# A change to a kernel

A Trainium2 kernel in raw Bass. Each change is traced through the code before it is run; then its result is given, and at the end why.

## The inputs

From the reference program:

~~~python
D_MODEL = 1024
BATCH = 1
SEQ = 512
DEPTH = 1
D_BRANCH = 512
N_BRANCHES = 3
EPS = 1e-6
GMLP_CHUNK = 128
GMLP_GROUPS = 4
GMLP_GDIM = D_BRANCH // GMLP_GROUPS
GLA_HEADS = 4
GLA_DK = D_BRANCH // 2 // GLA_HEADS
GLA_DV = D_BRANCH // GLA_HEADS
GLA_GATE_RANK = 16
GLA_GATE_TAU = 16.0
GLA_CHUNK = 64
DSA_HEADS = 4
DSA_HDIM = D_BRANCH // DSA_HEADS
DSA_IDX_HEADS = 4
DSA_IDX_DIM = 64
DSA_QBLOCK = 128
DSA_TOPK_MAX = 256
N_BUCKETS = 32
MAX_DISTANCE = 128
N_GROUPS = 4
EXPERTS_PER_GROUP = 4
N_EXPERTS = N_GROUPS * EXPERTS_PER_GROUP
D_EXPERT = 256
TOPK_IN_GROUP = 2
IN_SIZES = (
    D_BRANCH, D_BRANCH,
    GLA_HEADS * GLA_DK, GLA_HEADS * GLA_DK,
    GLA_HEADS * GLA_DV, GLA_HEADS * GLA_DV,
    GLA_GATE_RANK,
    DSA_HEADS * DSA_HDIM, DSA_HEADS * DSA_HDIM, DSA_HEADS * DSA_HDIM,
    DSA_IDX_HEADS * DSA_IDX_DIM, DSA_IDX_DIM, DSA_IDX_HEADS,
    N_BRANCHES * D_MODEL,
)
N_IN = sum(IN_SIZES)
N_META = 16
BLOCK_Q = 128
META_PAD = BLOCK_Q - N_META
def setup_inputs(seed=0):
    out = dict(first_inputs(seed))
    for name, value in second_inputs(seed + 1).items():
        if name != "x":
            out[name + "_2"] = value
    return out
def setup_inputs(seed=0):
    import zlib
    import numpy as np
    out = dict(_drawn_inputs(seed))
    spreads = {}
    factors = {'gmlp_ln_g': 4.503,
     'gmlp_ln_b': 22.964,
     'gmlp_b_s': 2.959,
     'gla_b_gate': 6.052,
     'gla_norm_g': 3.163,
     'dsa_qnorm_g': 8.0,
     'dsa_knorm_g': 8.0,
     'b_branch_gate': 4.775,
     'b_group': 51.369,
     'b_router': 44.499,
     'b_forget_2': 4.888,
     'g_ffn2_post_2': 3.684,
     'rel_bias': 4.629}
    for name, (base, spread) in spreads.items():
        noise = np.random.default_rng([zlib.crc32(name.encode()), seed]).standard_normal(out[name].shape)
        drawn = base * np.exp(spread * noise) if base else spread * noise
        out[name] = __import__('jax').numpy.asarray(drawn.astype(out[name].dtype))
    for name, factor in factors.items():
        out[name] = (out[name] * factor).astype(out[name].dtype)
    return out
~~~

## The kernel

This version passes the check below. Parts that the changes do not touch are left out, as marked.

~~~python
from contextlib import ExitStack
import numpy as np
import concourse.bass as bass
from concourse import mybir
F32 = mybir.dt.float32
F32R = mybir.dt.float32r
ALU = mybir.AluOpType
ACT = mybir.ActivationFunctionType
AX = mybir.AxisListType.X
P = 128
D = 1024
SQ_OWN = 3
KT = D // P
SEQ = 512
META = 16
TALL = SEQ + META
NTOK = SEQ // P
DB = 512
BT = DB // P
EPS = 1e-6
RING = 3
CH = 2048
# ... lines 23 to 33 left out
CHUNK = 64
# ... lines 35 to 39 left out
(Q2, K2, V2, F2, CB2, CC2, CI2, GA2, GC2) = np.cumsum([0, 512, 512, 512, 8, 512, 512, 512, 1024]).tolist()
# ... lines 41 to 50 left out
CONV_ROW = 48
# ... lines 52 to 57 left out
class PsumWalk:
# ... lines 59 to 61 left out
        self.more = 0
    def claim(self):
        if self.g >= SLOTS:
            self.eng.wait_ge(self.free[self.g % SLOTS], self.g // SLOTS + self.more)
# ... lines 66 to 69 left out
    def arrive(self):
        self.eng.wait_ge(self.ready[self.g % SLOTS], self.g // SLOTS + 1 + self.more)
        return self.g % SLOTS
    def release(self, ins):
        ins.then_inc(self.free[self.g % SLOTS], 1)
        self.g += 1
    def skip(self, n=1):
        self.g += n
    def wait_released(self, g):
        self.eng.wait_ge(self.free[g % SLOTS], g // SLOTS + 1 + self.more)
    def wait_made(self, g):
        self.eng.wait_ge(self.ready[g % SLOTS], g // SLOTS + 1 + self.more)
class Link:
    def __init__(self, eng, sem):
        self.eng, self.sem, self.n, self.more = eng, sem, 0, 0
    def mark(self, ins):
        self.n += 1
        ins.then_inc(self.sem, 1)
        return self.n
    def wait(self, n=None):
        self.eng.wait_ge(self.sem, (self.n if n is None else n) + self.more)
    def __call__(self, ins):
        self.mark(ins)
        self.wait()
# ... lines 94 to 97 left out
def build(nc, a, one_hot, out):
    with ExitStack() as ctx:
        BASE = 1280
        names = {}
        def at(name, off, shape, dt=F32):
            names[name] = off
            return nc.alloc_sbuf_tensor_at(name, [P] + list(shape), dt, offset=off)
        def sem(name):
            return ctx.enter_context(nc.semaphore(name))
        PS = ctx.enter_context(nc.psum_tensor("PS", [P, SLOTS, 2, 512], F32))
        B = BASE
        w_raw = at("w_raw", B, [RING, CH])
        w_lo = at("w_lo", B, [RING, CH], F32R); B += RING * CH * 4
        w_hi = at("w_hi", B, [RING, CH], F32R); B += RING * CH * 4
# ... lines 112 to 121 left out
        outside = at("outside", B, [P]); B += 512
        C1 = at("C1", B, [P]); B += 512
# ... lines 124 to 132 stand in the diff
        c_act = at("c_act", B, [KT]); B += 32
        iw = at("iw", B, [NTOK, 4]); B += 64
        b_fox = at("b_fox", B, [8]); B += 32
        relb = at("relb", B, [4]); B += 32
        eps = at("eps", B, [8]); B += 32
# ... lines 138 to 151 left out
        def ar(name, off, shape, dt=F32):
            assert off + int(np.prod(shape)) * 4 <= room, (name, off, room)
            return at(name, A0 + off, shape, dt)
# ... lines 155 to 203 left out
        kk = ar("kk", 12288, [2, SEQ])
        kkT = ar("kkT", 49152, [2, NTOK, P])
# ... lines 206 to 211 stand in the diff
        mt1 = ar("mt1", 73728, [2, SEQ])
        yacc = ar("yacc", 0, [KT, TALL])
# ... lines 214 to 218 left out
        TML = ar("TML", 16384, [NTOK, KT, P], F32R)
# ... lines 220 to 241 left out
        m_raw, m_lo, m_hi = [], [], []
        for x, off in enumerate([BASE + 16384 * q for q in range(3)] + [A0 + 81920, A0 + 49152, A0 + 16384]):
# ... lines 244 to 270 stand in the diff
        free = [sem(f"psum_free{s}") for s in range(SLOTS)]
        w_in_sem = [sem(f"chunk_landed{s}") for s in range(RING)]
        hi_done = sem("chunk_hi_done")
        split = sem("chunk_split")
        begun = sem("chunk_begun")
# ... lines 276 to 309 left out
        gla_act = sem("exp_done")
        exp_arg = sem("exp_argument_ready")
        negF_ready = sem("forget_sums_ready")
# ... lines 313 to 318 left out
        yh_ready = sem("y_hi_ready")
# ... lines 320 to 352 left out
        P1 = [("fm", D_IQ), ("tm", A_V), ("tm", A_V + 256), ("fm", A_U), ("fm", A_U + 256),
              ("tm", G_V), ("tm", G_V + 256), ("fm", G_Q), ("fm", G_K), ("fm", G_R), ("fm", G_R + 256),
              ("fm", D_Q), ("fm", D_Q + 256), ("fm", D_K), ("fm", D_K + 256), ("tm", D_V), ("tm", D_V + 256)]
# ... lines 356 to 358 left out
        MOD_PE = (1, 3, 5)
        MODS_AT = [2] + [1] * 14 + [0] * 2
# ... lines 361 to 371 stand in the diff
        block = ctx.enter_context(nc.Block())
        def mod_dve(n):
# ... lines 374 to 380 left out
        def _(sp):
            count = [0, 0]
# ... lines 383 to 389 stand in the diff
            def cols(name, c0):
                load(wk(name)[:, :, c0:c0 + 256], KT, 256)
            def load_mod(n):
                if 4 <= n < MOD1 and n - 4 not in MOD_PE:
                    sp.wait_ge(mod_used, mod_dve(n - 4) + 1)
                elif 4 <= n < MOD1:
                    g = MOD_TILE + n - 4
                    sp.wait_ge(ready[g % SLOTS], g // SLOTS + 1)
                elif n >= MOD1 + 2:
                    sp.wait_ge(mod_used, mod_dve(n - 2) + 1)
                dst, landed, _ = mod_slot(n)
                sp.dma_start(dst, wk("w_mod")[:, :, 256 * n:256 * n + 256]).then_inc(landed, 16)
            def row(name, r, n, tile, src=None):
                s = src if src is not None else a[name].rearrange("a (r n) -> (a r) n", n=P)
# ... lines 404 to 421 left out
            sp.dma_start(meta_sb[0:META, :], a["meta_tokens_2"]).then_inc(oh_in, 16)
# ... lines 423 to 433 left out
            sp.dma_start(b_fox[0:8, 0:1], a["b_forget_2"].rearrange("a h -> h a")).then_inc(small_in, 16)
# ... lines 435 to 453 left out
            sp.dma_start(ln_rows[:, 0, :], a["gmlp_ln_g"][0:1, :].to_broadcast([P, DB])).then_inc(gm_in, 16)
            sp.dma_start(ln_rows[:, 1, :], a["gmlp_ln_b"][0:1, :].to_broadcast([P, DB])).then_inc(gm_in, 16)
# ... lines 456 to 537 left out
        def _(pool):
# ... lines 539 to 541 left out
            pool.memset(eps[:, 0:1], EPS).then_inc(consts, 1)
            pool.memset(eps[:, 1:2], 1.0).then_inc(consts, 1)
            pool.wait_ge(consts, 5)
            pool.affine_select(out=ident[:, :], in_=ident[:, :], compare_op=ALU.not_equal, fill=1.0, base=0,
                               pattern=[[-1, P]], channel_multiplier=1).then_inc(consts, 1)
            pool.affine_select(out=tri[:, :], in_=ones[:, :], compare_op=ALU.is_ge, fill=0.0, base=0,
                               pattern=[[1, P]], channel_multiplier=-1).then_inc(consts, 1)
# ... lines 549 to 556 stand in the diff
            assert RING * (rounds + 1) == BEFORE_MOE
            with pool.Fori(0, rounds) as i:
                for s in range(RING):
                    split_chunk(RING + s, s, i)
# ... lines 561 to 565 left out
            rounds = (NCHUNK - BEFORE_MOE) // RING
            with pool.Fori(0, rounds) as i:
                for s in range(RING):
                    split_chunk(BEFORE_MOE + s, s, i)
            for c in range(BEFORE_MOE + RING * rounds, NCHUNK):
                split_chunk(c, c % RING)
        @block.tensor
        def _(pe):
            W = PsumWalk(pe, ready, free)
            mm = nc.tensor.matmul
            cur = {"c": 0, "more": 0}
            def begin_chunk():
                c = cur["c"]
# ... lines 579 to 584 stand in the diff
                if cur["fresh"]:
                    ins.then_inc(begun, 1)
                    cur["fresh"] = False
# ... lines 588 to 592 left out
                return ins
            def outs_of(s, T):
                return [(PS[:, s, b, 0:n], slice(c0, c0 + n)) for b, (c0, n) in enumerate(halves(T))]
# ... lines 596 to 602 stand in the diff
                        cs = slice(P * m, P * m + P)
                        if cur["h"] is not None and m == 0:
                            pe.wait_ge(hl_ready, cur["h"] + k + 1)
                        ins = three(outs_of(s, T), (hi[:, k, cs], lo[:, k, cs]), (rh(k), rl_(k)), k == 0, k == nk - 1)
# ... lines 607 to 609 left out
                cur["h"] = None
            def h_operands(t0_, T):
                return (lambda k: HH[:, k, t0_:t0_ + T]), (lambda k: HL[:, k, t0_:t0_ + T])
# ... lines 613 to 619 stand in the diff
                        for n, (l, r) in enumerate(((HH, hi), (HH, lo), (HL, hi))):
                            ins = product(PS[0:tn, s, 0, 0:256], l[:, k, t_0:t_0 + tn], r[:, k, :],
# ... lines 622 to 625 left out
            hcount = {"sq": 0, "sum": 0, "hl": 0, "hsq": 0, "mod": 0, "rs": 0}
            cur["h"] = None
# ... lines 628 to 649 left out
            def spread_root(T):
                hcount["rs"] += 1
                pe.wait_ge(rs_ready, hcount["rs"])
# ... lines 653 to 754 left out
            def head_norms(n):
# ... lines 756 to 764 left out
                pe.wait_ge(rs_ready, hcount["rs"])
# ... lines 766 to 846 left out
            def merge(n_br, yh, yl, t0_):
                rh_, rl_ = h_operands(t0_, SEQ)
                for mq in range(2):
                    c0, g0 = cur["c"], W.g
                    def body(n, n_static):
                        for _ in range(2):
                            fm_chunk(KT, 2, rh_, rl_, SEQ)
                        if n_static is not None:
                            if mq == 0 and n_static == 0:
                                ycount["yl"] += BT * n_br
                                pe.wait_ge(yl_ready, ycount["yl"])
                        fm_chunk(BT, 4, lambda k: yk(yh, n, k), lambda k: yk(yl, n, k), SEQ)
                    def yk(y, n, k):
                        if isinstance(n, int):
                            return y[:, BT * n + k, :]
                        return y[:, bass.ds(n * BT + k, 1), :].rearrange("p a n -> p (a n)")
                    body(0, 0)
                    with pe.Fori(0, n_br - 1) as i:
                        cur["c"], W.g = c0 + 3, g0 + 8
                        cur["more"], W.more = i * 3, i * 2
                        body(i + 1, None)
                    cur["c"], W.g = c0 + 3 * n_br, g0 + 8 * n_br
                    cur["more"], W.more = 0, 0
# ... lines 870 to 933 left out
            def gate_up_half(u, half):
# ... lines 935 to 945 left out
                lo = m_lo[x][:, :].rearrange("p (g k f) -> p g k f", g=2, k=4)
# ... lines 947 to 991 left out
            def swiglu(units, T, t0_):
# ... lines 993 to 997 left out
                def down(n, par, more=0):
                    pe.wait_ge(moe_act, base + n + 1 + more)
# ... lines 1000 to 1058 left out
            def fox_transposes(x):
                m, i = FOX[x]
                pe.wait_ge(pn2_ready, x + 1)
                for part in range(1 if i < NTOK - 1 else 2):
                    s = W.claim()
                    for e in range(2) if i < NTOK - 1 else (part,):
                        src = pr2[:, x % 3, e, :]
# ... lines 1066 to 1091 left out
            at_step = {"n": 0}
            def fox_step():
                n = at_step["n"]
                at_step["n"] += 1
                if n == 8:
                    for g in range(1, 5):
                        W.wait_released(W.g - g)
                if n < len(FOX):
                    fox_logits(*FOX[n])
                if 0 <= n - 2 < len(FOX):
                    fox_transposes(n - 2)
                if 0 <= n - 4 < len(FOX) and FOX[n - 4][1] % 2 == 1:
                    fox_values(n - 4)
            for n_p, (kind, c0) in enumerate(P2):
# ... lines 1106 to 1114 left out
                if n_p == FOX_FROM:
                    W.wait_released(W.g - 1)
                    pe.wait_ge(negF_ready, 1)
# ... lines 1118 to 1142 left out
        def _(act):
# ... lines 1144 to 1147 left out
            def ps(s, T=SEQ):
                return PS[:, s, 0, 0:T] if T <= 512 else PS[:, s, 0:2, 0:T // 2]
            def sv(ap, T):
                return ap if T <= 512 else ap.rearrange("p (b n) -> p b n", b=2)
# ... lines 1152 to 1158 left out
            def norm(T, src, shift=None, split=True, tiles=True):
                for k in range(KT):
# ... lines 1161 to 1165 left out
                    af(Hf[:, k, 0:T], src(k), ACT.Square).then_inc(sq_ready, 1)
# ... lines 1167 to 1170 left out
            def shift_and_split(T, shift=None):
                for k in range(KT):
# ... lines 1173 to 1179 left out
                    af(HH[:, k, 0:T], Hf[:, k, 0:T], ACT.Copy).then_inc(hh_ready, 1)
            hi = {"c": 0, "rounds": 0}
            def next_hi():
                c = hi["c"]
                if c >= NCHUNK:
                    return
                rounds = hi["rounds"]
                act.wait_ge(w_in_sem[c % RING], 16 * (c // RING + 1) + rounds * 16)
                if c >= RING:
                    act.wait_ge(begun, c - 1 + rounds * RING)
                af(w_hi[:, c % RING, :], w_raw[:, c % RING, :], ACT.Copy).then_inc(hi_done, 1)
                hi["c"] += 1
# ... lines 1192 to 1215 left out
            def tm(dst, c0, func=ACT.Copy):
                for t in range(NTOK):
                    evac(dst[:, t, c0:c0 + 256], func, src=lambda s: PS[:, s, 0, 0:256])
            def fm(dst, m0, func=ACT.Copy):
# ... lines 1220 to 1227 left out
            for n, (_, c0) in enumerate(P1):
                if n == n_p1 - 1:
                    evac(wsT[:, :, :], src=lambda s: PS[:, s, 0, :].rearrange("p (g t) -> p g t", g=4))
                    act.wait_ge(var_ready, 1)
                    af(rstd[:, :], mv[:, :, 1], ACT.Sqrt, bias=eps[:, 0:1]).then_inc(std_ready, 1)
# ... lines 1233 to 1286 left out
            L.wait()
            for j in range(2):
                L.mark(af((t0, t1)[j][:, :], (t0, t1)[j][:, :], ACT.Exp, scale=-1.0))
            L.wait()
            for j in range(2):
                af((t0, t1)[j][:, :], (t0, t1)[j][:, :], ACT.Ln, bias=eps[:, 1:2]).then_inc(gla_act, 1)
            seq = 0
            for j in range(2):
                for _ in range(7):
                    seq += 1
                    act.wait_ge(exp_arg, seq)
# ... lines 1298 to 1303 left out
                    af(bb, bb, ACT.Exp, scale=1.0 / 16).then_inc(gla_act, 1)
# ... lines 1305 to 1307 left out
            act.wait_ge(exp_arg, seq + 1)
            af(ebl[:, :, :], ebl[:, :, :], ACT.Exp, scale=1.0 / 16).then_inc(gla_act, 1)
            W.skip(7)
            for h in range(4):
                evac(og[:, h, :].rearrange("p (c b t) -> p b c t", b=2, t=CHUNK),
                     src=lambda s: PS[:, s, :, 0:SEQ // 2].rearrange("p b (c t) -> p b c t", t=CHUNK))
            head_norms(4)
            def merge(srcs, yh, sg_, n_br, bias):
                n_["ysrc"] += 1
                act.wait_ge(y_src, n_["ysrc"])
                for n, y in enumerate(srcs):
                    af(yh[:, n, :], y, ACT.Copy).then_inc(yh_ready, 1)
                for mq in range(2):
                    g0 = W.g
                    def body(n):
                        for m in range(4):
                            if m % 2 == 0:
                                next_hi()
                            if not (mq == 0 and isinstance(n, int)):
                                W.wait_released(g_base[0] - 4 + m)
                            k = {} if bias is None else {"bias": bias(n, 4 * mq + m)}
                            evac(sg_[:, m, :], ACT.Sigmoid, **k)
                        next_hi()
                        W.skip(4)
                    g_base = [g0]
                    c0 = hi["c"]
                    if mq == 0:
                        act.wait_ge(yl_ready, n_["yl"])
                    body(0)
                    with act.Fori(0, n_br - 1) as i:
                        W.g = g0 + 8
                        g_base[0] = g0 + 8
                        W.more = i * 2
                        hi["c"], hi["rounds"] = c0 + 3, i
                        body(i + 1)
                    W.more = 0
                    hi["c"], hi["rounds"] = c0 + 3 * n_br, 0
                    W.g = g0 + 8 * n_br
            def merged_split():
                n_["merged"] += 1
                act.wait_ge(merged_ready, n_["merged"])
                for k in range(KT):
                    af(HH[:, k, 0:SEQ], Hf[:, k, 0:SEQ], ACT.Copy).then_inc(hh_ready, 1)
# ... lines 1351 to 1364 left out
            for k in range(KT):
# ... lines 1366 to 1370 left out
                af(Hf[:, k, 0:SEQ], Hf[:, k, 0:SEQ], ACT.Identity, bias=modc[:, 24 + k:25 + k]).then_inc(h2_ready, 1)
            def expert_hi(c):
                x = c % M_SLOTS
                act.wait_ge(m_landed[x], 32 * (c // M_SLOTS + 1))
                af(m_hi[x][:, :], m_raw[x][:, :], ACT.Copy).then_inc(m_hi_done, 1)
            evac(rrow[0:20, :], src=lambda s: PS[0:20, s, 0, :])
            for t in range(NTOK):
# ... lines 1378 to 1381 left out
                af(TMH[:, t, :, :].rearrange("p k (m a) -> p m a k", a=16),
                   PS[:, s, :, :].rearrange("p b (m a k) -> p (b m) a k", a=16, k=KT), ACT.Copy).then_inc(tmh_ready, 1)
# ... lines 1384 to 1386 left out
            for k in range(KT):
# ... lines 1388 to 1391 left out
                act.sem_inc(xs_hi, 1)
                W.skip(1)
                if k == 1:
                    act.wait_ge(ex_ready, 1)
                    L(af(rt[:, 0, :, :], rt[:, 0, :, :], ACT.Exp))
                    af(rt[:, 15, :, 0:1], rt[:, 15, :, 0:1], ACT.Exp).then_inc(ex_done, 1)
            act.wait_ge(sched_ready, 1)
            def block_hi(blk):
                j = act.value_load(sched[0:1, 0, blk:blk + 1], min_val=0, max_val=NTOK - 1)
                af(XBH[:, blk % 2, :, :].rearrange("p k n -> p (k n)"),
                   XSH[:, bass.ds(j, 1), :, :].rearrange("p j k n -> p (j k n)"), ACT.Copy).then_inc(xb_hi, 1)
# ... lines 1403 to 1409 left out
            def act_rows(u):
# ... lines 1411 to 1413 left out
                af(m_aT[:, :, :].rearrange("p k n -> p (k n)"), PS[:, 1, u % 2, 0:256], ACT.Copy).then_inc(at_ready, 1)
# ... lines 1415 to 1418 left out
            for n in range(UNITS):
# ... lines 1420 to 1428 left out
                if n % N_GRP == 0 and n // N_GRP >= N_GRP:
                    sorted_y = n // N_GRP - N_GRP
                    act.wait_ge(y_added, sorted_y + N_GRP)
                    af(YSH[:, sorted_y, :], ysort[:, sorted_y, :], ACT.Copy).then_inc(ysh_ready, 1)
            act.wait_ge(y_added, BLOCKS)
            af(YSH[:, NTOK - 1, :], ysort[:, NTOK - 1, :], ACT.Copy).then_inc(ysh_ready, 1)
# ... lines 1435 to 1437 left out
            def swiglu(units, T, last=False):
# ... lines 1439 to 1453 left out
                with act.Fori(0, pairs) as i:
                    W.g, W.more = g0, i * 6
                    hi["c"], hi["rounds"] = c0, i * 2
                    for _ in range(2):
                        gates(True)
                        next_hi()
                        W.skip(KT)
                W.g, W.more = g0 + 24 * pairs, 0
                hi["c"], hi["rounds"] = c0 + 6 * pairs, 0
                for n in range(2 * pairs, units):
                    if n + 1 < units:
                        gates(True)
                    next_hi()
                    W.skip(KT)
            norm(TALL, every)
# ... lines 1469 to 1492 stand in the diff
                act.wait_ge(max_ready, x + 1)
                for e in range(2):
                    if e == 0 or i == NTOK - 1:
                        s = W.arrive()
                    src = PS[:, s, e, 0:n_all] if i < NTOK - 1 else PS[:, s, :, :].rearrange("p b n -> p (b n)")[:, 0:n_all]
                    c = 2 * x + e
                    ins = af(pr2[:, x % 3, e, 0:n_all], src, ACT.Exp, bias=nmax[:, c:c + 1], scale=0.125, accum_out=den[:, c:c + 1])
# ... lines 1500 to 1520 left out
            at_step = {"n": 0}
            def fox_step():
                n = at_step["n"]
                at_step["n"] += 1
                if n < len(FOX):
                    fox_exp(n)
                if 0 <= n - 2 < len(FOX):
                    fox_hi(n - 2)
                if 0 <= n - 4 < len(FOX) and FOX[n - 4][1] % 2 == 1:
                    fox_out(n - 4)
            for x, c0 in enumerate(KQV):
                next_hi()
                for t in range(2 if x % 3 < 2 else 5):
# ... lines 1534 to 1536 left out
                    if x % 3 == 0:
                        ins = af(sv(kh[:, m, :], TALL), ps(s, TALL), ACT.Copy)
                    elif x % 3 == 1:
                        ins = af(qh[:, m, :], ps(s), ACT.Copy)
                    else:
# ... lines 1542 to 1553 stand in the diff
            W.skip(8)
            norm(SEQ, y_real, split=False)
            norm(SEQ, real, tiles=False)
            swiglu(FF_UNITS, SEQ, last=True)
            norm(SEQ, y_real, split=False)
            for t in range(NTOK):
                for half in range(2):
                    s = W.arrive()
                    ins = af(o_tok[:, t, 512 * half:512 * half + 512], ps(s), ACT.Copy)
                    W.release(ins)
                    W.wait_released(W.g - 1)
                    act.sem_inc(o_ready, 1)
        @block.vector
        def _(dve):
# ... lines 1568 to 1570 left out
            tt, ts, stt = v_.tensor_tensor, v_.tensor_scalar, v_.scalar_tensor_tensor
            n_ = {"r": 0, "hh": 0, "mod": 0, "hn": 0, "sq": 0, "p": 0, "y": 0}
            def ps(s, T=SEQ):
                return PS[:, s, 0, 0:T] if T <= 512 else PS[:, s, 0:2, 0:T // 2]
            def sv(ap, T):
                return ap if T <= 512 else ap.rearrange("p (b n) -> p b n", b=2)
            def h_lo(T):
                for k in range(KT):
                    n_["hh"] += 1
                    dve.wait_ge(hh_ready, n_["hh"])
                    tt(HL[:, k, 0:T], Hf[:, k, 0:T], HH[:, k, 0:T].bitcast(F32), ALU.subtract).then_inc(hl_ready, 1)
# ... lines 1582 to 1598 left out
            def apply_rms(T, src, gain, post=None, split=True):
# ... lines 1600 to 1608 left out
                if post is not None:
                    L.wait()
                    W.wait_released(W.g - 1)
                    for k in range(KT):
                        n_["r"] += 1
                        tt(post(k), post(k), Hf[:, k, 0:T], ALU.add).then_inc(r_ready, 1)
# ... lines 1615 to 1617 left out
            def mod_products():
# ... lines 1619 to 1629 left out
                stt(o, raw[:, KT - 1, :], c_act[:, KT - 1:KT], o, ALU.mult, ALU.add).then_inc(macc_ready, 1)
                dve.wait_ge(macc_ready, d + 1)
                dve.sem_inc(mod_used, 1)
# ... lines 1633 to 1639 left out
            dve.sem_inc(cols_ready, 1)
# ... lines 1641 to 1647 left out
            dve.sem_inc(dist_ready, 1)
# ... lines 1649 to 1682 left out
            for n, (kind, _) in enumerate(P1):
# ... lines 1684 to 1686 left out
                if n == n_p1 - 1:
# ... lines 1688 to 1692 left out
                    L.wait()
# ... lines 1694 to 1704 left out
                    L.wait()
                    for t in range(NTOK):
                        L.mark(tt(v[:, t, :], v[:, t, :], ln_rows[:, 0, :], ALU.mult))
                    L.wait()
# ... lines 1709 to 1714 left out
                if n == 0:
                    for x in range(12):
# ... lines 1717 to 1720 left out
                        src = relu_s[:, x % 2, 0:w]
# ... lines 1722 to 1748 left out
            L.wait()
            dve.sem_inc(gmlp_done, 1)
            def head_norms(items):
                for x, (src, gain, before, after) in enumerate(items):
                    if before:
                        before()
                    tt(sqh[:, x, :], src, src, ALU.mult).then_inc(hsq_ready, 1)
# ... lines 1756 to 1768 left out
            def attention(combos, logits, pr, scale, width):
                N = len(combos)
                for n in range(N + 3):
                    if n < N:
# ... lines 1773 to 1775 left out
                        ts(nmax[:, c:c + 1], nmax[:, c:c + 1], -scale, None, ALU.mult).then_inc(lg_ready, 1)
                    if 0 <= n - 1 < N:
# ... lines 1778 to 1783 left out
                        ts(p, p, rden[:, c:c + 1], None, ALU.mult).then_inc(pn_ready, 1)
# ... lines 1785 to 1805 left out
            for j in range(2):
                W.skip(1)
                tj = (t0, t1)[j]
                dve.wait_ge(gla_act, j + 1)
# ... lines 1810 to 1813 left out
            L.wait()
            seq = 0
            tb = (t0, t1, t2)
            taken = []
            for j in range(2):
                Bj = Bc[:, j, :]
                for x in range(8):
                    if x < 7:
                        b = tb[(seq + x) % 3][:, :]
                        if seq + x >= 3:
                            L.wait(taken[seq + x - 3])
# ... lines 1825 to 1838 left out
                    if x >= 1:
                        y = x - 1
                        b = tb[(seq + y) % 3][:, :]
                        dve.wait_ge(gla_act, 2 + seq + y + 1)
# ... lines 1843 to 1856 left out
                L.wait()
                dve.sem_inc(gla_dve, 1)
# ... lines 1859 to 1864 left out
            dve.sem_inc(exp_arg, 1)
            dve.wait_ge(gla_act, 2 + seq + 1)
# ... lines 1867 to 1875 left out
            dve.sem_inc(gla_dve, 1)
# ... lines 1877 to 1881 left out
            L.wait()
            def merge(srcs, yh, yl, sg_, mt, n_br):
                dve.sem_inc(y_src, 1)
                for k in range(KT):
                    L.mark(v_.memset(Hf[:, k, 0:SEQ], 0.0))
                L.wait()
                for n, y in enumerate(srcs):
                    n_["y"] += 1
                    dve.wait_ge(yh_ready, n_["y"])
                    tt(yl[:, n, :], y, yh[:, n, :].bitcast(F32), ALU.subtract).then_inc(yl_ready, 1)
                for mq in range(2):
                    g0 = W.g
                    def body():
                        W.skip(4)
                        for m in range(4):
                            s = W.arrive()
                            W.wait_released(W.g - 4)
                            W.release(tt(mt[:, m % 2, :], ps(s), sg_[:, m, :], ALU.mult))
                            W.wait_released(W.g - 1)
                            h = Hf[:, 4 * mq + m, 0:SEQ]
                            L(tt(h, h, mt[:, m % 2, :], ALU.add))
                    body()
                    with dve.Fori(0, n_br - 1) as i:
                        W.g = g0 + 8
                        W.more, L.more = i * 2, i * 4
                        body()
                    W.g = g0 + 8 * n_br
                    W.more = L.more = 0
                    L.n += 4 * (n_br - 2)
                dve.sem_inc(merged_ready, 1)
                h_lo(SEQ)
# ... lines 1913 to 1922 left out
            dve.sem_inc(area_free, 1)
# ... lines 1924 to 1930 left out
            def rows_lo(t):
# ... lines 1932 to 1934 left out
                lo = TML[:, t, :, :].rearrange("p k (m a) -> p m a k", a=16)
# ... lines 1936 to 1956 left out
            dve.sem_inc(gsel_ready, 1)
# ... lines 1958 to 1969 left out
            for t in range(NTOK):
                ts(perm[:, t, :], iota[:, :], rt[:, 6, t, 0:1], None, ALU.is_equal).then_inc(perm_ready, 1)
# ... lines 1972 to 1988 left out
            dve.sem_inc(sched_ready, 1)
# ... lines 1990 to 1996 left out
            dve.sem_inc(ex_ready, 1)
            def expert_lo(n):
# ... lines 1999 to 2001 left out
                tt(m_lo[x][:, :], m_raw[x][:, :], m_hi[x][:, :].bitcast(F32), ALU.subtract).then_inc(m_lo_dve, 1)
            W.g = after_pos
            for k in range(KT):
# ... lines 2005 to 2009 left out
                dve.sem_inc(xs_lo, 1)
                if k == 0:
                    expert_lo(0)
                if k == 2:
# ... lines 2014 to 2025 left out
                    dve.sem_inc(cmb_ready, 1)
# ... lines 2027 to 2037 left out
            L.wait()
# ... lines 2039 to 2051 left out
            def add_block(blk):
                dve.wait_ge(m_used, chunk_c(N_GRP * blk + N_GRP - 1) + 1)
                y = ysort[:, bass.ds(blocks[blk], 1), :].rearrange("p j n -> p (j n)")
                tt(y, y, PS[:, 2 + blk % 2, :, :].rearrange("p b n -> p (b n)"), ALU.add).then_inc(y_added, 1)
            def sorted_lo(j):
                dve.wait_ge(ysh_ready, j + 1)
                tt(YSL[j][:, :], ysort[:, j, :], YSH[:, j, :].bitcast(F32), ALU.subtract).then_inc(ysl_ready, 1)
# ... lines 2059 to 2084 left out
            def swiglu(units, T):
                for k in range(KT):
                    L.mark(v_.memset(yacc[:, k, 0:T], 0.0))
                L.wait()
# ... lines 2089 to 2125 left out
            def c2(n):
                return lambda k: C2[:, 8 * n + k:8 * n + k + 1]
            L.mark(ts(gain1[:, :], C2[:, 8:16], 0.5, None, ALU.mult))
            L.mark(ts(gain2[:, :], C2[:, 40:48], 0.5, None, ALU.mult))
            L.wait()
            every = lambda k: R[:, k, 0:TALL]
            real = lambda k: R[:, k, META:TALL]
            norm(TALL, every, c2(0))
# ... lines 2134 to 2141 stand in the diff
            L.mark(v_.tensor_copy(outR[:, :], outside[:, :]))
# ... lines 2143 to 2172 stand in the diff
                n_all = META + P * (i + 1)
                top = nmax[:, 2 * x:2 * x + 2]
# ... lines 2175 to 2184 left out
                ts(top, top, -0.125, None, ALU.mult).then_inc(max_ready, 1)
# ... lines 2186 to 2194 left out
            def fox_lo(x, g):
# ... lines 2196 to 2199 left out
                for part in range(1 if i < NTOK - 1 else 2):
# ... lines 2201 to 2208 left out
                    else:
                        tt(PTl[hf_][:, part, :, q], PS[:, s, 0, :].rearrange("p (j q) -> p j q", q=P),
                           PTh[hf_][:, part, :, q].bitcast(F32), ALU.subtract)
                        ins = tt(PMl[0:META, hf_, part, q], PS[0:META, s, 1, 0:P], PMh[0:META, hf_, part, q].bitcast(F32), ALU.subtract)
# ... lines 2213 to 2215 left out
            at_step = {"n": 0}
            def fox_step():
                n = at_step["n"]
                at_step["n"] += 1
                if 0 <= n - 3 < len(FOX):
                    fox_lo(n - 3, t_at[n - 3])
                if n < len(FOX):
                    fox_max(n)
                if 0 <= n - 1 < len(FOX):
                    fox_scale(n - 1)
                if 0 <= n - 2 < len(FOX):
# ... lines 2227 to 2232 stand in the diff
                for t in range(2 if x % 3 < 2 else 5):
                    kqv += 1
# ... lines 2235 to 2237 left out
                    if x % 3 == 0:
                        ins = tt(sv(kl[:, m, :], TALL), ps(s, TALL), sv(kh[:, m, :].bitcast(F32), TALL), ALU.subtract)
                    elif x % 3 == 1:
                        ins = tt(ql[:, m, :], ps(s), qh[:, m, :].bitcast(F32), ALU.subtract)
                    else:
# ... lines 2243 to 2254 stand in the diff
            for b in range(1, 5):
                W.wait_released(W.g - b)
# ... lines 2257 to 2260 left out
            dve.sem_inc(r_done, 1)
# ... lines 2262 to 2285 left out
~~~

## The check

Each version is built for the chip and then run in the instruction-level simulator with its race detector on. The run must end, and the outputs must be finite and agree with the reference within bounds. A version can fail by a data race, a semaphore race, a deadlock, NaN or inf, wrong values, a read of memory that it has not written, or a refusal by the build. The simulator fills memory that was never written with NaN and refuses most reads of bytes that still belong to an earlier tile.

## Change 1, to the kernel above

~~~diff
--- before.py
+++ after.py
@@ -124,9 +124,6 @@
         C2 = at("C2", B, [P]); B += 512
         modc = at("modc", B, [48]); B += 192
         w_route = at("w_route", B, [KT, 20]); B += 640
-        identR = at("identR", B, [P], F32R); B += 512
-        outR = at("outR", B, [P], F32R); B += 512
-        selF = at("selF", B, [8], F32R); B += 32
         w_forget = at("w_forget", B, [KT, 8]); B += 256
         w_gate2 = at("w_gate2", B, [256]); B += 1024
         rs = at("rs", B, [TALL]); B += TALL * 4
@@ -206,6 +203,7 @@
         attT = ar("attT", 53248, [4, NTOK, CHUNK])
         og = ar("og", 57344, [4, SEQ])
         Sall = ar("Sall", 16384, [8, 2, P])
+        w_lo1 = ar("w_lo1", 77824, [RING, CH], F32R)
         YH = ar("YH", 8192, [12, SEQ], F32R)
         YL = ar("YL", 49152, [12, SEQ], F32R)
         sg1 = ar("sg1", 0, [4, SEQ])
@@ -244,27 +242,30 @@
             m_raw.append(at(f"m_raw{x}", off, [CH]))
             m_lo.append(at(f"m_lo{x}", off, [CH], F32R))
             m_hi.append(at(f"m_hi{x}", off + 8192, [CH], F32R))
-        yc2 = ar("yc2", 0, [4, SEQ])
-        ya2 = ar("ya2", 8192, [4, SEQ])
-        kh = ar("kh", 16384, [4, TALL], F32R)
-        kl = ar("kl", 24832, [4, TALL], F32R)
-        qh = ar("qh", 33280, [4, SEQ], F32R)
-        ql = ar("ql", 41472, [4, SEQ], F32R)
-        vh = ar("vh", 49664, [5, DB], F32R)
-        vl = ar("vl", 59904, [5, DB], F32R)
-        PTh = [ar("PT0h", 70144, [2, 2, 256], F32R), ar("PT1h", 78336, [2, 4, 256], F32R)]
-        PTl = [ar("PT0l", 74240, [2, 2, 256], F32R), ar("PT1l", 86528, [2, 4, 256], F32R)]
-        PMl = ar("PMl", 94720, [2, 2, 256], F32R)
+        pc = ar("pc", 0, [4, TALL])
+        ya2 = ar("ya2", 8448, [4, SEQ])
+        kh = ar("kh", 16640, [4, TALL], F32R)
+        kl = ar("kl", 25088, [4, TALL], F32R)
+        qh = ar("qh", 33536, [4, SEQ], F32R)
+        ql = ar("ql", 41728, [4, SEQ], F32R)
+        vh = ar("vh", 49920, [5, DB], F32R)
+        vl = ar("vl", 60160, [5, DB], F32R)
+        PTh = [ar("PT0h", 70400, [2, 2, 256], F32R), ar("PT1h", 78592, [2, 4, 256], F32R)]
+        PTl = [ar("PT0l", 74496, [2, 2, 256], F32R), ar("PT1l", 86784, [2, 4, 256], F32R)]
+        PMl = ar("PMl", 94976, [2, 2, 256], F32R)
+        ytmp = ar("ytmp", 99072, [SEQ])
+        identR = ar("identR", 101120, [P], F32R)
+        outR = ar("outR", 101632, [P], F32R)
+        selF = ar("selF", 102144, [8], F32R)
         pr2 = hf("pr2", 0, [3, 2, TALL])
         PMh = hf("PMh", 12672, [2, 2, 256], F32R)
-        FS = ar("FS", 98816, [TALL], F32R)
-        negF = ar("negF", 78336, [TALL])
-        fz = ar("fz", 80448, [2, TALL])
-        pc = ar("pc", 86528, [4, TALL])
-        YH2 = ar("YH2", 16384, [8, SEQ], F32R)
-        YL2 = ar("YL2", 32768, [8, SEQ], F32R)
-        sg2 = ar("sg2", 49664, [4, SEQ])
-        mt2 = ar("mt2", 57856, [2, SEQ])
+        FS = at("FS", names["rs"], [TALL], F32R)
+        fz = ar("fz", 78592, [2, TALL])
+        negF = ar("negF", 82816, [TALL])
+        YH2 = ar("YH2", 16640, [8, SEQ], F32R)
+        YL2 = ar("YL2", 33024, [8, SEQ], F32R)
+        sg2 = ar("sg2", 49920, [4, SEQ])
+        mt2 = ar("mt2", 58112, [2, SEQ])
         o_tok = ar("o_tok", 0, [NTOK, D])
         dist_dram = nc.dram_tensor("dist_dram", (4, 640), F32, kind="Internal").ap()
         ready = [sem(f"psum_ready{s}") for s in range(SLOTS)]
@@ -361,11 +362,10 @@
         SMALL_TILE = 24
         n_p1, n_m1, n_wo = len(P1), 18, 4
         n_ff, n_p2, n_m2 = 3 * FF_UNITS, 12, 12
-        P2 = [("fm", CC2), ("fm", CC2 + 256), ("fm", CI2), ("fm", CI2 + 256), ("fm", CB2), ("fm", CB2 + 256),
-              ("fm", K2), ("fm", Q2), ("tm", V2), ("fm", K2 + 256), ("fm", Q2 + 256), ("tm", V2 + 256)]
-        KQV = [c0 for _, c0 in P2[6:]]
-        FOX_FROM = 9
-        FORGET_AT = 2
+        P2 = [("fm", K2), ("fm", Q2), ("tm", V2), ("fm", K2 + 256), ("fm", Q2 + 256), ("tm", V2 + 256),
+              ("fm", CC2), ("fm", CC2 + 256), ("fm", CI2), ("fm", CI2 + 256), ("fm", CB2), ("fm", CB2 + 256)]
+        KQV = [c0 for _, c0 in P2[:6]]
+        FORGET_AT, FOX_FROM = 1, 3
         FOX = [(m, i) for m in range(4) for i in range(NTOK)]
         NCHUNK = n_p1 + n_m1 + n_wo + n_ff + n_p2 + n_m2 + n_wo + n_ff
         BEFORE_MOE = n_p1 + n_m1 + n_wo
@@ -383,7 +383,10 @@
             def load(src, shape_k, n, more=0):
                 c = count[0]
                 if c >= RING:
-                    sp.wait_ge(begun, c - RING + 2 + more)
+                    if c < BEFORE_MOE:
+                        sp.wait_ge(split, c - RING + 1 + more)
+                    else:
+                        sp.wait_ge(begun, c - RING + 2 + more)
                 dst = w_raw[:, c % RING, :].rearrange("p (k n) -> p k n", k=shape_k)
                 sp.dma_start(dst, src).then_inc(w_in_sem[c % RING], 16)
                 count[0] += 1
@@ -549,8 +552,9 @@
             pool.affine_select(out=outside[:, :], in_=outside[:, :], compare_op=ALU.is_ge, fill=OUTSIDE, base=0,
                                pattern=[[-1, P]], channel_multiplier=1).then_inc(consts, 1)
             def split_chunk(c, s, more=0):
+                lo = w_lo1 if c < BEFORE_MOE else w_lo
                 pool.wait_ge(hi_done, c + 1 + more * RING)
-                pool.tensor_tensor(w_lo[:, s, :], w_raw[:, s, :], w_hi[:, s, :].bitcast(F32), ALU.subtract).then_inc(split, 1)
+                pool.tensor_tensor(lo[:, s, :], w_raw[:, s, :], w_hi[:, s, :].bitcast(F32), ALU.subtract).then_inc(split, 1)
             for c in range(RING):
                 split_chunk(c, c)
             rounds = (BEFORE_MOE - RING) // RING
@@ -579,6 +583,7 @@
                 pe.wait_ge(split, c + 1 + cur["more"])
                 cur["c"] += 1
                 cur["fresh"] = True
+                cur["lo"] = w_lo1 if c < BEFORE_MOE else w_lo
                 return c % RING
             def product(o, l, r, **k):
                 ins = mm(o, l, r, **k)
@@ -596,7 +601,7 @@
             def fm_chunk(nk, mt, rh, rl_, T, after=None):
                 s_w = begin_chunk()
                 hi = w_hi[:, s_w, :].rearrange("p (k n) -> p k n", k=nk)
-                lo = w_lo[:, s_w, :].rearrange("p (k n) -> p k n", k=nk)
+                lo = cur["lo"][:, s_w, :].rearrange("p (k n) -> p k n", k=nk)
                 for m in range(mt):
                     s = W.claim()
                     for k in range(nk):
@@ -613,7 +618,7 @@
             def tm_chunk(tiles, after=None):
                 s_w = begin_chunk()
                 hi = w_hi[:, s_w, :].rearrange("p (k n) -> p k n", k=KT)
-                lo = w_lo[:, s_w, :].rearrange("p (k n) -> p k n", k=KT)
+                lo = cur["lo"][:, s_w, :].rearrange("p (k n) -> p k n", k=KT)
                 for t_0, tn in tiles:
                     s = W.claim()
                     for k in range(KT):
@@ -1469,24 +1474,14 @@
             swiglu(FF_UNITS, TALL)
             norm(TALL, lambda k: yacc[:, k, 0:TALL], split=False)
             norm(TALL, every, tiles=False)
-            for m in range(4):
-                if m % 2 == 0:
-                    next_hi()
+            def forget():
                 s = W.arrive()
-                W.release(af(sv(pc[:, m, :], TALL), ps(s, TALL), ACT.Copy))
-            s = W.arrive()
-            W.release(af(fz[0:8, 0, :].rearrange("p (b n) -> p b n", b=2), PS[0:8, s, 0:2, 0:TALL // 2], ACT.Identity,
-                         bias=b_fox[0:8, 0:1]))
-            W.wait_released(W.g - 1)
-            L(af(fz[0:8, 1, :], fz[0:8, 0, :], ACT.Abs))
-            L(af(fz[0:8, 1, :], fz[0:8, 1, :], ACT.Exp, scale=-1.0))
-            af(fz[0:8, 1, :], fz[0:8, 1, :], ACT.Ln, bias=eps[0:8, 1:2]).then_inc(gla_act, 1)
-            for _ in range(2):
-                next_hi()
-                W.skip(2)
-            for _ in range(2):
-                next_hi()
-                W.skip(2)
+                W.release(af(fz[0:8, 0, :].rearrange("p (b n) -> p b n", b=2), PS[0:8, s, 0:2, 0:TALL // 2], ACT.Identity,
+                             bias=b_fox[0:8, 0:1]))
+                W.wait_released(W.g - 1)
+                L(af(fz[0:8, 1, :], fz[0:8, 0, :], ACT.Abs))
+                L(af(fz[0:8, 1, :], fz[0:8, 1, :], ACT.Exp, scale=-1.0))
+                af(fz[0:8, 1, :], fz[0:8, 1, :], ACT.Ln, bias=eps[0:8, 1:2]).then_inc(gla_act, 1)
             def fox_exp(x):
                 m, i = FOX[x]
                 n_all = META + P * (i + 1)
@@ -1542,12 +1537,23 @@
                         n, vc = P if t < 4 else META, c0 - V2
                         ins = af(vh[0:n, t, vc:vc + 256], PS[0:n, s, 0, 0:256], ACT.Copy)
                     ins.then_inc(kqv_hi, 1)
-                    if x >= 3:
+                    if x >= FOX_FROM:
                         fox_step()
+                if x == 0:
+                    forget()
+            for m in range(12):
+                if m % 2 == 0:
+                    next_hi()
+                if m < 4:
+                    s = W.arrive()
+                    W.release(af(sv(pc[:, m, :], TALL), ps(s, TALL), ACT.Copy))
+                else:
+                    W.skip(1)
+                fox_step()
             while at_step["n"] < len(FOX) + 4:
                 fox_step()
             n_["yl"] += 8
-            merge([ya2[:, k, :] for k in range(4)] + [yc2[:, k, :] for k in range(4)], YH2, sg2, 2, None)
+            merge([ya2[:, k, :] for k in range(4)] + [pc[:, k, META:TALL] for k in range(4)], YH2, sg2, 2, None)
             merged_split()
             for _ in range(4):
                 next_hi()
@@ -2134,8 +2140,6 @@
             swiglu(FF_UNITS, TALL)
             norm(TALL, lambda k: yacc[:, k, 0:TALL], lambda k: gain1[:, k:k + 1], post=every)
             norm(TALL, every, c2(2))
-            W.skip(4)
-            W.skip(1)
             L.mark(ts(FS[:, :], ones[:, 0:1].to_broadcast([P, TALL]), 0.0, None, ALU.mult))
             L.mark(ts(selF[:, :], ones[:, 0:8], 0.0, None, ALU.mult))
             L.mark(v_.tensor_copy(identR[:, :], ident[:, :]))
@@ -2143,30 +2147,18 @@
             L.wait()
             for b in range(4):
                 L.mark(v_.tensor_copy(selF[32 * b:32 * b + 8, :], ident[32 * b:32 * b + 8, 32 * b:32 * b + 8]))
-            dve.wait_ge(gla_act, 2 + seq + 1 + 1)
-            L(stt(fz[0:8, 1, :], fz[0:8, 0, :], 0.0, fz[0:8, 1, :], ALU.min, ALU.subtract))
-            L(v_.memset(fz[0:8, 0, :], 1.0))
-            L(v_.tensor_tensor_scan(negF[0:8, :], fz[0:8, 0, :], fz[0:8, 1, :], 0.0, ALU.mult, ALU.subtract))
-            L(ts(negF[0:8, :], negF[0:8, :], float(8), None, ALU.mult))
-            L.mark(v_.tensor_copy(FS[0:8, :], negF[0:8, :]))
-            L(v_.tensor_copy(FS[64:72, :], negF[0:8, :]))
-            L.mark(tt(FS[32:40, :], negF[0:8, :], FS[0:8, :].bitcast(F32), ALU.subtract))
-            L(tt(FS[96:104, :], negF[0:8, :], FS[0:8, :].bitcast(F32), ALU.subtract))
-            dve.sem_inc(negF_ready, 1)
-            for m in range(4):
-                s = W.arrive()
-                W.wait_released(W.g - 5)
-                W.release(tt(sv(pc[:, m, :], TALL), ps(s, TALL), sv(pc[:, m, :], TALL), ALU.mult))
-                W.wait_released(W.g - 1)
-                for j in range(3):
-                    src, w = pc[:, m, META - 2 + j:META - 2 + j + SEQ], C2[:, CONV_ROW + 4 * j + m:CONV_ROW + 4 * j + m + 1]
-                    if j == 0:
-                        L(ts(yc2[:, m, :], src, w, None, ALU.mult))
-                    else:
-                        L(stt(yc2[:, m, :], src, w, yc2[:, m, :], ALU.mult, ALU.add))
-            for m in range(4):
-                s = W.arrive()
-                W.release(tt(yc2[:, m, :], ps(s), yc2[:, m, :], ALU.mult))
+            L.wait()
+            def forget_sums():
+                dve.wait_ge(gla_act, 2 + seq + 1 + 1)
+                L(stt(fz[0:8, 1, :], fz[0:8, 0, :], 0.0, fz[0:8, 1, :], ALU.min, ALU.subtract))
+                L(v_.memset(fz[0:8, 0, :], 1.0))
+                L(v_.tensor_tensor_scan(negF[0:8, :], fz[0:8, 0, :], fz[0:8, 1, :], 0.0, ALU.mult, ALU.subtract))
+                L(ts(negF[0:8, :], negF[0:8, :], float(8), None, ALU.mult))
+                L.mark(v_.tensor_copy(FS[0:8, :], negF[0:8, :]))
+                L(v_.tensor_copy(FS[64:72, :], negF[0:8, :]))
+                L.mark(tt(FS[32:40, :], negF[0:8, :], FS[0:8, :].bitcast(F32), ALU.subtract))
+                L(tt(FS[96:104, :], negF[0:8, :], FS[0:8, :].bitcast(F32), ALU.subtract))
+                dve.sem_inc(negF_ready, 1)
             logit_groups, fox_parts = {}, {"n": 0}
             def fox_max(x):
                 m, i = FOX[x]
@@ -2227,6 +2219,7 @@
                     t_at[n - 2] = W.g
                     W.skip(1 if FOX[n - 2][1] < NTOK - 1 else 2)
                 if 0 <= n - 4 < len(FOX) and FOX[n - 4][1] % 2 == 1:
+                    at_step["out"] = W.g
                     W.skip(1)
             kqv = 0
             for x, c0 in enumerate(KQV):
@@ -2243,12 +2236,36 @@
                         n, vc = P if t < 4 else META, c0 - V2
                         ins = tt(vl[0:n, t, vc:vc + 256], PS[0:n, s, 0, 0:256], vh[0:n, t, vc:vc + 256].bitcast(F32), ALU.subtract)
                     W.release(ins)
-                    if x >= 3:
+                    if x >= FOX_FROM:
                         fox_step()
+                if x == 0:
+                    W.skip(1)
+                if x == 1:
+                    forget_sums()
+            cc_group = []
+            for m in range(12):
+                t = m % 4
+                if m < 4:
+                    cc_group.append(W.g)
+                    W.skip(1)
+                elif m < 8:
+                    s = W.arrive()
+                    W.wait_released(cc_group[t])
+                    W.release(tt(sv(pc[:, t, :], TALL), ps(s, TALL), sv(pc[:, t, :], TALL), ALU.mult))
+                    W.wait_released(W.g - 1)
+                    w = [C2[:, CONV_ROW + 4 * j + t:CONV_ROW + 4 * j + t + 1] for j in range(3)]
+                    L(ts(ytmp[:, :], pc[:, t, META - 2:META - 2 + SEQ], w[0], None, ALU.mult))
+                    L(stt(ytmp[:, :], pc[:, t, META - 1:META - 1 + SEQ], w[1], ytmp[:, :], ALU.mult, ALU.add))
+                    L(stt(pc[:, t, META:TALL], pc[:, t, META:TALL], w[2], ytmp[:, :], ALU.mult, ALU.add))
+                else:
+                    s = W.arrive()
+                    W.release(tt(pc[:, t, META:TALL], ps(s), pc[:, t, META:TALL], ALU.mult))
+                fox_step()
             while at_step["n"] < len(FOX) + 4:
                 fox_step()
             W.wait_released(W.g - 1)
-            merge([ya2[:, k, :] for k in range(4)] + [yc2[:, k, :] for k in range(4)], YH2, YL2, sg2, mt2, 2)
+            W.wait_released(at_step["out"])
+            merge([ya2[:, k, :] for k in range(4)] + [pc[:, k, META:TALL] for k in range(4)], YH2, YL2, sg2, mt2, 2)
             for m in range(KT):
                 s = W.arrive()
                 W.release(v_.tensor_copy(yacc[:, m, 0:SEQ], ps(s)))
~~~

### Trace

1. Inventory, in diff order.
- identR, outR and selF leave the persistent list.
- w_lo1 [3, 2048] is added at area offset 77824.
- The second layer is re-laid: pc at 0, ytmp new, yc2 gone, FS placed on `names["rs"]`, fz and negF moved, YH2/YL2/sg2/mt2 shifted by 256.
- P2 now starts with K, Q, V; FORGET_AT = 1, FOX_FROM = 3.
- SP load waits on `split` when c < BEFORE_MOE.
- Pool and PE pick w_lo1 or w_lo.
- ACT: forget() follows x == 0, and a 12-group loop carries fox steps.
- DVE: forget_sums after x == 1, convolution in place through ytmp, a new wait on `at_step["out"]`.

2. Space. w_lo1 is 3·2048·4 = 24576 bytes, 77824 to 102400. `mt1` ends at 73728 + 4096 = 77824, so these abut. selF ends at 102176. The old top was FS, 98816 + 2112 = 100928. Persistent space shrinks by 512 + 512 + 32 = 1056. The definition of `room` is left out, so the total cannot be formed; nothing printed shows the assertion failing. Tenants in the left-out lines 155 to 203 are equally unseen.

3. Does the earlier load overwrite live bytes? w_raw and w_lo share one address (B advances only after w_lo), which is why the old load waited for `begun`. Now chunk 3 waits for split >= 1, chunk 20 for split >= 18, chunk 38 for split >= 36. Split of c-3 reads w_raw after hi_done, so both raw reads are finished. PE reads w_lo1 and w_hi, neither of which this DMA touches. In a runtime loop `more` is added to a monotone count. Closed.

4. Is w_lo1's slot rewritten under PE? Pool writes chunk c after hi_done >= c+1; ACT reached it after `begun` >= c - 1, meaning chunk c-2 has a completed matmul. TensorE matmuls complete in program order by the Trainium skill's PSUM page, so chunk c-3 is finished. For c = 3: begun >= 2, chunk 1 begun, chunk 0 done. The same chain protects w_hi.

5. Boundary. BEFORE_MOE = 17 + 18 + 4 = 39, and 3·(12 + 1) = 39. Pool's first loop has static c = 3..5, writing w_lo1; the next has 39..41, writing w_lo. In PE's merge loop, c0 + 3 stays below 39 for the first layer. Load 39 waits begun >= 38: chunk 37 has begun, so chunk 36, the last user of slot 0, is complete. Sides agree.

6. Can an expert load hit w_lo1? m slot 3 is A0+81920 to 98304, inside w_lo1. Its waits are left out. Slots 0 to 2 cover BASE to BASE+49152, including w_hi[2], which chunk 38 reads. If the SP queue loads slots in order, slot 2's load, which lands on w_hi[1], already has to follow chunk 37, and slot 3 comes after it. No printed line opens a hole.

7. FS on rs: is rs still needed? FS is first written by DVE after norm(TALL, every, c2(2)), which consumed the spread root from PSUM. The next norm comes after merge and the output projection. FS is last read by logits 15, before that merge. No attention line printed uses rs. The zero fill covers all P rows; `L.wait()` orders it before the eight-row copies, and another wait follows selF.

8. Forget group. PE makes it at FORGET_AT = 1, after K's two groups; the line itself is left out, but with the old value 2 it followed four CC groups, matching the old ACT and DVE skips. ACT calls forget() after x == 0; DVE skips one after x == 0. Counts agree. DVE processes Q, then waits gla_act; ACT has issued Ln before Q. No cycle. `negF_ready` is raised before x = 3, where PE waits.

9. Do fz and negF collide with PT1h? fz is 78592 to 82816, negF to 84928, PT1h 78592 to 86784. ACT writes PT1h only after transposes, hence after exp and `max_ready`, which DVE raises after the final L in forget_sums. Ordered.

10. Fox steps. x = 3, 4, 5 give 2 + 2 + 5 = 9 steps, 0..8; twelve groups give 9..20, so 21 calls against a bound of 20. Step 20: n-2 = 18, n-3 = 17, n-4 = 16, all outside 16 entries, so it is empty on each engine. Step 8's four-release wait sits after V's last tile as before. PE's `after` selection is left out; FOX_FROM governs it as far as printed.

11. Can four PSUM slots lock with the new groups? Worst step, n = 13: tile, logits 13, two transposes for 11, values 9. The next tile reuses logits 13's slot, which ACT frees in exp 13. Next logits 14 reuses the first transpose slot, freed by DVE's fox_lo(11), the first action of step 14. Before it DVE needs that step's tile, already produced, and `cc_group[1]`, released by ACT at m = 1. ACT's fox_hi(11) was in step 13. At m = 4 (n = 13) DVE waits cc_group[0], released by ACT at m = 0. No cycle.

12. Convolution. CC: ACT writes pc[m]. CI: DVE waits for that release, multiplies in place, waits for its own release, then three L operations. Inputs start at 14, 15, 16 with w[0], w[1], w[2], the old taps. The third writes 16..527 elementwise over its own input; ytmp (99072 to 101120) has each use waited. pc's columns 14 and 15 remain. CB multiplies pc[META:TALL] by a SEQ-wide tile. VectorE takes one PSUM input each time. pc[t] is not shared with another t.

13. Addresses. pc 0 to 8448, ya2 to 16640, kh to 25088: adjacent, no overlap. The old yacc at 0 to 16896 was consumed by the norm before K could be projected. PMl ends at 99072 where ytmp starts.

14. Merge entry. The last group is now CB m = 11, released by DVE; values 15 at step 19 is recorded as `at_step["out"]` before the skip. DVE waits both, so y_src follows ACT's ya2 writes and all DVE pc writes, VectorE's queue being strict FIFO. Hf's memset over pr2 and PMh follows values 15. The later yacc write reaches 16832, into YH2, after the output projection of the merged data.

15. Weighing. The riskiest new access is the early DMA into w_raw, closed by `sp.wait_ge(split, c - RING + 1 + more)` with lo moved to w_lo1. The residue is unseen: phase-one tenants above 77824, `room`, and rs's other rows. No printed line fails, so a pass is forecast.

Verdict before the run: it passes the check (chance of passing: 77 in 100).

### Result

The version passed the check.

## Why change 1 passed

A near version failed with a data race:

~~~text
RaceCondition: Single-core race (core 0)
READ(ya2_191) without proper synchronization with prior op WRITE(ya2_191) which is Activation instruction #648, but this READ is only synchronized with Activation instructions through #646.
Prior Instruction I-11385 : ACT Activation wait:S[psum_ready2]>=124 out=[dt.float32@ya2_191_set+1792:[[2048, 64], [1, 256]]] in=[dt.float32@PS_set+2048:[[4096, 64], [1, 256]], 0, 1, 0] func=ActivationFunctionType.Copy 
Current Instruction I-11391 : ACT Activation out=[dt.float32r@YH2_212_set+1536:[[4096, 128], [1, 512]]] in=[dt.float32@ya2_191_set+1536:[[2048, 128], [1, 512]], 0, 1, 0] func=ActivationFunctionType.Copy  update:S[y_hi_ready]++1
~~~

From that version to this one:

~~~diff
--- before.py
+++ after.py
@@ -2220,4 +2220,5 @@
                     W.skip(1 if FOX[n - 2][1] < NTOK - 1 else 2)
                 if 0 <= n - 4 < len(FOX) and FOX[n - 4][1] % 2 == 1:
+                    at_step["out"] = W.g
                     W.skip(1)
             kqv = 0
@@ -2264,4 +2265,5 @@
                 fox_step()
             W.wait_released(W.g - 1)
+            W.wait_released(at_step["out"])
             merge([ya2[:, k, :] for k in range(4)] + [pc[:, k, META:TALL] for k in range(4)], YH2, YL2, sg2, mt2, 2)
             for m in range(KT):
~~~

The weak point is the hand-over of `ya2` to the merge. Step n = 19 makes the values group of combination 15 and falls at m = 10, because K, Q and V use steps 0 to 8. The m = 11 tile follows. At the merge, `W.wait_released(W.g - 1)` therefore names a tile that DVE releases itself, and says nothing about ACT's last `ya2` write. In the kernel before the change the values group was the last PSUM group, so the same line covered it.

The near version has only that line, and the message names the pair. I-11385 writes `ya2` from element 1792 for 256 columns: row 3, columns 256 to 511, the output of the values group of combination 15. I-11391 reads row 3 from element 1536 into `YH2`. It is synchronized only through Activation #646, and the write is #648.

This version records `at_step["out"] = W.g` before the skip and adds `W.wait_released(at_step["out"])`. DVE then raises `y_src` only after ACT's release, and ACT waits on `y_src` before it copies. The rule comes from the message: ACT's own program order does not count as synchronization. The Trainium skill's VectorE page likewise measures stale same-engine reads. The near version's effect on a chip was not run.

The trace in hindsight. The forecast was right. Step 14 decided it: "The last group is now CB m = 11, released by DVE", with values 15 at step 19 and both waits in place. Steps 10 and 14 recount correctly. Step 15 ranked the early `w_raw` DMA as riskiest, while the near version broke at the access closed in step 14. Steps 2, 6, 7 and 8 leaned on left-out lines: `room`, the area tenants, the expert-load waits, the uses of `rs`, and PE's forget group. The pass settles these doubts for the checker only.

To carry over. When independent PSUM groups are moved in among another pipeline's steps, recount which group a closing `wait_released(W.g - 1)` names and which engine releases it. Each buffer handed on needs a wait or an explicit drain that reaches its own last writer, even where writer and reader share an engine.
